# A change to a kernel

A Trainium2 kernel in Tile for eight cores. Each change is traced through the code before it is run; then its result is given, and at the end why.

## The inputs

From the reference program:

~~~python
D_MODEL = 1024
BATCH = 1
SEQ = 512
DEPTH = 1
DEC_BATCH = 1
DEC_SEQ = 1024
PAST_LEN = 128
HEAD_DIM = 64
H_A = 8
KV_A = 2
G_A = H_A // KV_A
H_B = 8
KV_B = 2
G_B = H_B // KV_B
D_A = H_A * HEAD_DIM
D_B = H_B * HEAD_DIM
D_MIX = D_A + D_B
IN_COLS = (H_A + 2 * KV_A + H_B + 2 * KV_B) * HEAD_DIM
WINDOW = 128
BLOCK = 128
KSPAN = BLOCK + 2 * WINDOW
NUM_BUCKETS = 32
MAX_DISTANCE = 128
GRID_W = 64
ROPE_THETA = 10000.0
AX_PAIRS = HEAD_DIM // 4
N_EXPERTS = 16
CAPACITY_FACTOR = 2
D_EXPERT = 512
D_PLE = 256
EPS = 1e-6
NEG = -1e30
kernel_name = "hymba_hybrid_encoder_ec_moe"
_drawn_inputs = setup_float32
def setup_float32(seed: int = 0) -> dict:
    key = jax.random.key(0)
    ks = jax.random.split(key, 24)
    f = jnp.float32
    def nrm(k, shape, scale):
        return jax.random.normal(k, shape, f) * scale
    def gain(k, shape):
        return 1.0 + 0.02 * jax.random.normal(k, shape, f)
    return {
        "x_prompt": nrm(ks[0], (BATCH, SEQ, D_MODEL), 1.0),
        "x_sample": nrm(ks[1], (DEC_BATCH, DEC_SEQ, D_MODEL), 1.0),
        "p_prompt": nrm(ks[2], (DEPTH, BATCH, SEQ, D_PLE), 1.0),
        "p_sample": nrm(ks[3], (DEPTH, DEC_BATCH, DEC_SEQ, D_PLE), 1.0),
        "g_attn": gain(ks[4], (DEPTH, D_MODEL)),
        "w_in": nrm(ks[5], (DEPTH, D_MODEL, IN_COLS), D_MODEL ** -0.5),
        "sink_a": nrm(ks[6], (DEPTH, H_A), 0.5),
        "rel_bias": nrm(ks[7], (NUM_BUCKETS, H_A), 0.5),
        "gq_b": gain(ks[8], (DEPTH, HEAD_DIM)),
        "gk_b": gain(ks[9], (DEPTH, HEAD_DIM)),
        "g_out_a": gain(ks[10], (DEPTH, D_A)),
        "g_out_b": gain(ks[11], (DEPTH, D_B)),
        "w_out": nrm(ks[12], (DEPTH, D_MIX, D_MODEL), D_MIX ** -0.5),
        "g_ffn": gain(ks[13], (DEPTH, D_MODEL)),
        "w_router": nrm(ks[14], (DEPTH, D_MODEL, N_EXPERTS), D_MODEL ** -0.5),
        "w_gate": nrm(ks[15], (DEPTH, N_EXPERTS, D_MODEL, D_EXPERT), D_MODEL ** -0.5),
        "w_up": nrm(ks[16], (DEPTH, N_EXPERTS, D_MODEL, D_EXPERT), D_MODEL ** -0.5),
        "w_down": nrm(ks[17], (DEPTH, N_EXPERTS, D_EXPERT, D_MODEL), D_EXPERT ** -0.5),
        "g_ple": gain(ks[18], (DEPTH, D_MODEL)),
        "w_ple_gate": nrm(ks[19], (DEPTH, D_MODEL, D_MODEL), D_MODEL ** -0.5),
        "w_ple_proj": nrm(ks[20], (DEPTH, D_PLE, D_MODEL), D_PLE ** -0.5),
        "g_final": gain(ks[21], (D_MODEL,)),
    }
def setup_float32(seed=0):
    import zlib
    import numpy as np
    out = dict(_drawn_inputs(seed))
    spreads = {}
    factors = {'sink_a': 8.0,
     'gq_b': 4.538,
     'gk_b': 4.208,
     'g_out_a': 4.457,
     'g_out_b': 4.335,
     'g_ffn': 4.518,
     'g_ple': 8.0,
     'g_final': 2.746}
    for name, (base, spread) in spreads.items():
        noise = np.random.default_rng([zlib.crc32(name.encode()), seed]).standard_normal(out[name].shape)
        drawn = base * np.exp(spread * noise) if base else spread * noise
        out[name] = __import__('jax').numpy.asarray(drawn.astype(out[name].dtype))
    for name, factor in factors.items():
        out[name] = (out[name] * factor).astype(out[name].dtype)
    return out
def setup_inputs():
    return {k: jnp.asarray(v).astype(jnp.bfloat16) for k, v in setup_float32(0).items()}
~~~

## The kernel

This version passes the check below. Parts that the changes do not touch are left out, as marked.

~~~python
import numpy as np
from contextlib import ExitStack
import concourse.bass as bass
from concourse import mybir
from concourse.libnrt import PhysicalAddress
from concourse.masks import make_identity
from concourse.replica_groups import get_dma_mask_from_physical, logical_to_physical_core_id
BF = mybir.dt.bfloat16
F16 = mybir.dt.float16
F32 = mybir.dt.float32
OP = mybir.AluOpType
AF = mybir.ActivationFunctionType
AX = mybir.AxisListType
NEG = -1e30
G8 = [list(range(8))]
EPS = 1e-6
def input_shard_spec():
    m = ("core_a", "core_b", "hbm")
    return {
        "x_prompt": (None, m, None),
        "x_sample": (None, m, None),
        "p_prompt": (None, None, m, None),
        "p_sample": (None, None, m, None),
        "w_gate": (None, m, None, None),
        "w_up": (None, m, None, None),
        "w_down": (None, m, None, None),
    }
def _t5_bucket(rel):
    n = np.abs(rel)
    ret = np.where(rel > 0, 16, 0)
    nf = np.maximum(n, 1).astype(np.float32)
    large = 8 + (np.log(nf / np.float32(8)) / np.float32(np.log(16.0)) * np.float32(8)).astype(np.int32)
    large = np.minimum(large, 15)
    return ret + np.where(n < 8, n, large)
# ... lines 35 to 59 left out
def kernel(tc, ins, outs):
    nc = tc.nc
    V, S, PE, GP, SY = nc.vector, nc.scalar, nc.tensor, nc.gpsimd, nc.sync
# ... lines 63 to 68 left out
    FD = nc.dram_tensor("f_dram", [8, 512], BF)
    pid_s = SY.partition_id()
    pid_g = GP.partition_id()
    with ExitStack() as st:
# ... lines 73 to 76 left out
        def C(shape, dt, name, pool=None):
            return (pool or cp).tile(shape, dt, name=name)
        ring, turn = ["pqpqp"], [0]
        def pm(dt=F32, k=None):
            if k is None:
                k = ring[0][turn[0] % len(ring[0])]
                turn[0] += 1
            if k == "a":
                return pacc(dt)
            return {"p": pmp, "q": pmq}[k].tile([128, 512] if dt == F32 else [128, 1024], dt, name="pm" + k)
        def pacc(dt=F32):
            return pap.tile([128, 512] if dt == F32 else [128, 1024], dt, name="pacc")
        class Exchange:
            def __init__(self, outs, n):
                self.cm = tc.collective(replica_groups=G8, shared_outs=outs, sems=n)
                with tc.high_priority():
                    self.cc = self.cm.__enter__()
                self.n, self.i = n, 0
            def send(self, pairs, kind="repeat"):
                sem, tot = self.cc.sems[self.i], 0
                with tc.high_priority():
                    for o, i, pat in pairs:
                        tot += self.cc.remote_dma_broadcast_einops(o, i, remote_sem=sem, **{kind: pat})
                    self.cc.wait_inc(sem, tot, acquire=[o for o, _, _ in pairs])
                self.i += 1
                if self.i == self.n:
                    self.cm.__exit__(None, None, None)
# ... lines 104 to 113 left out
        S.dma_start(out=gr[0:8, :], in_=ins["g_attn"][0].rearrange("(c p) -> c p", p=128))
# ... lines 115 to 143 left out
        V.tensor_tensor(out=pairm[:, 0, :], in0=id32[:, 0:64], in1=id32[:, 64:128], op=OP.add)
        V.tensor_copy(out=pairm[:, 1, :], in_=pairm[:, 0, :])
# ... lines 146 to 153 left out
        def rms_r(dst, ss, n, np_=128, late=False, over=1.0):
            w = ss.shape[-1]
            V.tensor_scalar(out=dst, in0=ss, scalar1=over**2 / n, scalar2=EPS * over**2, op0=OP.mult, op1=OP.add)
            i_ = GP.tensor_tensor(out=dst, in0=dst, in1=mhalf[0:np_, 0:w], op=OP.pow)
            if late:
                tc.keep_in_program_order(i_)
# ... lines 160 to 184 left out
        KB = C([128, 2, 8, 128], F16, "KB", sa)
        KHB = C([128, 2, 8, 128], F16, "KHB", sa)
        KBP = C([128, 2, 8, 64], F16, "KBP", at)
        KHBP = C([128, 2, 8, 64], F16, "KHBP", at)
        VBS = C([128, 8, 2, 130], F16, "VBS", sa)
        KA = C([128, 12, 2, 192], F16, "KA", sa)
        VAS = C([128, 10, 2, 130], F16, "VAS", sa)
        VP = C([128, 12, 2, 130], F16, "VP", at)
# ... lines 193 to 196 left out
        BT = C([128, 8, 384], BF, "BT", at)
# ... lines 198 to 208 left out
        V.tensor_copy(out=gT[:, 0:8], in_=pg[:, 0:8])
# ... lines 210 to 213 left out
        for hf in range(2):
# ... lines 215 to 218 left out
            xg = pw.tile([128, 512], F32, name="t1")[:].rearrange("p (c n) -> p c n", c=4)
# ... lines 220 to 226 left out
        xg = pw.tile([128, 512], F32, name="t1")[:].rearrange("p (c f n) -> p c f n", c=4, f=2)
        V.tensor_tensor(out=xg[:], in0=pt[:, 0:512].rearrange("p (c f n) -> p c f n", c=4, f=2),
                        in1=gT[:, 0:8].rearrange("p (f c) -> p c f", f=2).unsqueeze(3).to_broadcast([128, 4, 2, 64]), op=OP.mult)
        S.copy(xph[:], xg[:])
        V.tensor_tensor(out=xpl[:], in0=xg[:], in1=xph[:], op=OP.subtract)
        for t in (KHB, KHBP):
            for p0, p1, v in ((64, 128, 0.0), (64, 65, 1.0)):
                i_ = V.memset(t[p0:p1], v)
                tc.keep_in_program_order(i_)
        for k in "BA":
            GP.memset(Q2s[k][:, :, 64:128], 0.0)
# ... lines 238 to 240 left out
        def projS(a, b):
            pS = pm()
            for off, a0 in ((0, a), (256, b)) if b != a + 256 else ((0, a),):
                n = 512 if b == a + 256 else 256
                for c in range(8):
                    PE.matmul(pS[:, off : off + n], xh[:, c, :], win[:, c, a0 : a0 + n], start=(c == 0), stop=False)
                    PE.matmul(pS[:, off : off + n], xl[:, c, :], win[:, c, a0 : a0 + n], start=False, stop=(c == 7))
            vS = pa.tile([128, 512], F32, name="vS%d" % a)
            S.activation(vS[:], pS[:], AF.Copy, scale=rS[:, 0:1])
            return vS
        def projP(a, b):
            pP = pm()
            for c in range(8):
                for i, src in enumerate((xph, xpl)):
                    for j, a0 in enumerate((a, b)):
                        PE.matmul(pP[j * 64 : j * 64 + 64, 0:256], src[:, c % 4, c // 4, :], win[:, c, a0 : a0 + 256],
                                  start=(c == 0 and i == 0), stop=(c == 7 and i == 1))
            vP = pa.tile([128, 256], F32, name="vP%d" % a)
            S.activation(vP[:], pP[:, 0:256], AF.Copy, scale=rP[:, 0:1])
            return vP
        def normrope(val, p0, p1, H, i, nm, extra, dst):
            CT, ST = rope[nm]
# ... lines 263 to 266 left out
            sq = pw.tile([128, 512], F32, name="sq")[p0:p1, 0:w]
            S.activation(sq, val, AF.Square)
            ms = pw.tile([128, 8], F32, name="ms")[p0:p1, 0:H]
            V.reduce_sum(ms, sq.rearrange("p (h d) -> p h d", d=64), axis=AX.X)
            V.tensor_scalar(out=ms, in0=ms, scalar1=1.0 / 64 / extra**2, scalar2=EPS / extra**2, op0=OP.mult, op1=OP.add)
            GP.tensor_tensor(out=ms, in0=ms, in1=mhalf[p0:p1, 0:H], op=OP.pow)
            t1 = pw.tile([128, 512], F32, name="t1")[p0:p1, 0:w]
            t2 = pw.tile([128, 512], F32, name="t2")[p0:p1, 0:w]
            V.tensor_tensor(out=t1.rearrange("p (h d) -> p h d", d=64), in0=v3,
                            in1=CT[p0:p1, i, :].unsqueeze(1).to_broadcast([n, H, 64]), op=OP.mult)
            t24 = t2.rearrange("p (h j t) -> p h j t", j=32, t=2)
            for t in range(2):
                GP.tensor_tensor(out=t24[:, :, :, t], in0=v4[:, :, :, 1 - t],
                                 in1=ST[p0:p1, i, t, :].unsqueeze(1).to_broadcast([n, H, 32]), op=OP.mult)
            V.tensor_tensor(out=t1, in0=t1, in1=t2, op=OP.add)
            V.tensor_tensor(out=dst.rearrange("p (h d) -> p h d", d=64), in0=t1.rearrange("p (h d) -> p h d", d=64),
                            in1=ms.unsqueeze(2).to_broadcast([n, H, 64]), op=OP.mult)
        rope = {}
        for nm, cs in (("S", csS), ("P", csP)):
            CT = C([128, 2, 64], F32, "CT" + nm, pa)
            ST = C([128, 2, 2, 32], F32, "ST" + nm, pa)
            for i in range(2):
                g2 = gqk[:, i, :].rearrange("p (j t) -> p j t", t=2)
                GP.tensor_tensor(out=CT[:, i, :].rearrange("p (j t) -> p j t", t=2), in0=g2,
                                in1=cs[:, 0:32].unsqueeze(2).to_broadcast([128, 32, 2]), op=OP.mult)
                V.scalar_tensor_tensor(out=ST[:, i, 0, :], in0=g2[:, :, 1], scalar=-1.0, in1=cs[:, 32:64], op0=OP.mult, op1=OP.mult)
                GP.tensor_tensor(out=ST[:, i, 1, :], in0=g2[:, :, 0], in1=cs[:, 32:64], op=OP.mult)
# ... lines 294 to 303 left out
        KS_ = {k: C([128, 2, 192], F16, "KS" + k, pa) for k in "AB"}
        VS_ = C([128, 2, 2, 130], F16, "VSs", pa)
        VP_ = C([128, 2, 130], F16, "VPs", pa)
        kcP = pa.tile([128, 2, 128], F16, name="kcP")
        for k, p0 in (("B", 0), ("A", 64)):
            o = 0 if k == "B" else 256
            if k == "B":
                krS = pw.tile([128, 128], F32, name="krS")
                normrope(kvS[:, 0:128], 0, 128, 2, 1, "S", 1.0, krS[:])
                krP = pw.tile([128, 128], F32, name="krP")
                normrope(kvP[0:64, 0:128], 0, 64, 2, 1, "P", 1.0, krP[0:64, :])
                kvs, kvp = krS[:], krP[0:64, :]
            else:
                for src, vd in ((kvS[:].rearrange("p (k w g d) -> p k w g d", k=2, w=2, d=64)[:, :, 1], VS_[:]),
# ... lines 318 to 320 left out
                    GP.tensor_copy(out=hi, in_=src)
                    GP.tensor_tensor(out=lo, in0=src, in1=hi, op=OP.subtract)
                P4 = "R p g n -> S p R g n"
                xkv.send([(VBS[:], VS_[:, 0], P4)])
                kvs, kvp = kvS[:, 256:384], kvP[64:128, 0:128]
            kc = pw.tile([128, 2, 128], F16, name="kc")
            for src, dst in ((kvs, kc[:]), (kvp, kcP[p0 : p0 + 64])):
                k3 = src.rearrange("p (g d) -> p g d", d=64)
                V.tensor_copy(out=dst[:, :, 0:64], in_=k3)
                V.tensor_tensor(out=dst[:, :, 64:128], in0=k3, in1=dst[:, :, 0:64], op=OP.subtract)
            pk = pacc(F16)
            for g in range(2):
                PE.transpose(pk[:, g * 128 : (g + 1) * 128], kc[:, g, :], idh[:])
            for g in range(2):
                PE.transpose(pk[:, 256 + g * 64 : 256 + (g + 1) * 64], kcP[p0 : p0 + 64, g, :], idh[p0 : p0 + 64, p0 : p0 + 64])
            S.copy(KS_[k][:, :, 0:128], pk[:, 0:256].rearrange("p (g n) -> p g n", g=2))
            S.copy(KS_[k][:, :, 128:192], pk[:, 256:384].rearrange("p (g n) -> p g n", g=2))
            if k == "B":
                P5 = "R p g n -> S p g R n"
# ... lines 340 to 343 left out
        def head_of(u, t):
            return 4 * (u // 2) + (u % 2) + 2 * t
        mres = {}
        hold = [False]
        def fixed(i_):
            if hold[0]:
                tc.keep_in_program_order(i_)
        def maxpass(k, nm):
            smp = nm == "S"
# ... lines 353 to 356 left out
            mx = sm.tile([128, 8, 2], F32, name="mx" + k + nm)
            nm16 = sm.tile([128, 8], F16, name="nm16" + k + nm)
            q2 = sm.tile([128, 8, 128], F16, name="q2" + k) if smp else pc.tile([128, 2, 4, 64], F16, name="q2P" + k)
            esk = None if k == "B" else pool.tile([128, 8], F32, name="esk" + nm)
            mres[k + nm] = (q2, esk)
            for u in range(ng):
                if smp:
# ... lines 364 to 384 left out
                if u % 4 == 3:
                    us = slice(u - 3, u + 1)
                    if k == "B" and smp:
                        V.tensor_tensor(out=mx[:, us, 0], in0=mx[:, us, 0], in1=mx[:, us, 1], op=OP.max)
                    if k == "A":
# ... lines 390 to 406 left out
                    if k == "A":
                        dsk = sm.tile([128, 8], F32, name="dsk" + nm)
                        V.tensor_tensor(out=dsk[:, us], in0=(sink8 if smp else sinkP)[:, us], in1=nm16[:, us], op=OP.add)
                        S.activation(esk[:, us], dsk[:, us], AF.Exp)
                yield
        J = C([128, 128], BF, "J", at)
        GP.memset(J[:], 0.0)
        GP.affine_select(out=J[:], in_=J[:], compare_op=OP.not_equal, fill=1.0, base=-127, pattern=[[1, 128]], channel_multiplier=1)
        JA = C([128, 2, 128], BF, "JA", at)
        GP.memset(JA[:], 0.0)
        GP.tensor_copy(out=JA[:, 0, 0:64], in_=J[:, 0:64])
        GP.tensor_copy(out=JA[:, 1, 64:128], in_=J[:, 0:64])
# ... lines 419 to 423 left out
        GP.tensor_copy(out=sink8[:], in_=sb[:])
# ... lines 425 to 427 left out
        def qgroup(k):
# ... lines 429 to 435 left out
            for nm, val, H, q2 in (("S", qS, 8, Q2s[k]), ("P", qP, 4, Q2p[k])):
                w = H * 64
                qr = pw.tile([128, 512], F32, name="sq")[:, 0:w]
# ... lines 439 to 443 left out
                q1s = pw.tile([128, 8, 128], F16, name="q1s")[:, 0:H]
                S.copy(q1s[:, :, 0:64], q3)
                V.tensor_copy(out=q1s[:, :, 64:128], in_=q1s[:, :, 0:64])
                V.tensor_tensor(out=q2[:, :, 0:64], in0=q3, in1=q1s[:, :, 0:64], op=OP.subtract)
                pq = pm(F16)
                for h in range(H):
# ... lines 450 to 459 left out
        GP.tensor_copy(out=KHB[0:64], in_=KB[0:64])
        GP.tensor_copy(out=KHBP[0:64], in_=KBP[0:64])
# ... lines 462 to 465 left out
        def mainpass(k, nm):
            q2, esk = mres[k + nm]
            smp = nm == "S"
            ng = 8 if smp else 4
# ... lines 470 to 478 left out
            for gs in ((0,), (1,)) if smp else ((0, 1),):
                for t in range(nkt):
# ... lines 481 to 484 left out
                    for gi, g in enumerate(gs):
# ... lines 486 to 491 left out
                        else:
                            kw, khw, vw = (KWS, KHWS, VWS) if smp else (KWP, KHWP, VWP)
                            ks, kh = kw[:, g, t * 128 : t * 128 + n], khw[:, g, t * 128 : t * 128 + n]
                            vt = vw[0:n, t, g, :]
                        vts.append(vt)
                        so = stt[0:n, gi * w : gi * w + w]
                        q1 = Q1S[k][:, 4 * g : 4 * g + 4, :] if smp else Q1P[k][:, g]
# ... lines 499 to 503 left out
                        if k == "A":
                            nq = 128 if smp else 64
                            if not smp or t != 1:
                                PE.matmul(so, mrow[:, 0 if smp else 1, t * 128 : t * 128 + n], E0[:, 0:w], start=False, stop=False, skip_group_check=True)
                            for i in range(4):
# ... lines 509 to 511 left out
                    cnt[0] += 1
                    if k == "B" and smp:
                        e32, eh, el = esets[i_ % 4]
                    else:
                        e32 = pe.tile([128, 512], F32, name="e32")
                        eh = pe.tile([128, 512], F16, name="eh")
                        el = pe.tile([128, 512], F16, name="el")
                    S.activation(e32[0:n, :], stt[0:n, :], AF.Exp)
                    if i_ % 2 == 0:
                        S.activation(eh[0:n, :], stt[0:n, :], AF.Exp)
                    else:
                        V.tensor_copy(out=eh[0:n, :], in_=e32[0:n, :])
                    on_g = i_ % 5 in (0, 2, 4)
                    i_ = (GP if on_g else V).tensor_tensor(out=el[0:n, :], in0=e32[0:n, :], in1=eh[0:n, :], op=OP.subtract)
                    if on_g and pin[0]:
                        tc.keep_in_program_order(i_)
                        pin[0] -= 1
                    def av(gs=gs, t=t, n=n, eh=eh, el=el, vts=vts):
                        for i in range(4):
                            if smp:
                                u, vt = gs[0] * 4 + i, vts[0]
                            else:
                                u, vt = i, vts[i // 2]
                            a = accs[u // 3]
                            c0 = (u % 3) * 130
                            first = not seen[u // 3]
                            seen[u // 3] = True
                            m_ = PE.matmul(a[:, c0 : c0 + 129], eh[0:n, i * 128 : (i + 1) * 128], vt[:, 0:129], start=first, stop=False, skip_group_check=True)
                            if i == 0:
                                fixed(m_)
                            PE.matmul(a[:, c0 + 64 : c0 + 129], el[0:n, i * 128 : (i + 1) * 128], vt[:, 64:129], start=False, stop=(t == nkt - 1), skip_group_check=True)
                    late.append(av)
                    if len(late) > (2 if k == "B" and smp else 1):
                        late.pop(0)()
                    yield
            for av in late:
                av()
            b0 = 0 if k == "A" else 1
            op_ = oS[:, b0 * 512 : b0 * 512 + 512].rearrange("p (h d) -> p h d", d=64) if smp else oP[:, b0 * 256 : b0 * 256 + 256].rearrange("p (h d) -> p h d", d=64)
            for b in range(len(accs)):
                u0 = 3 * b
                nu = min(3, ng - u0)
                a3 = accs[b][:, 0 : 130 * nu].rearrange("p (u d) -> p u d", d=130)
                la = pe.tile([128, 3, 64], F32, name="la")
                S.copy(la[:, 0:nu], a3[:, :, 0:64])
                den = pe.tile([128, 4], F32, name="den")
                if esk is not None:
                    V.tensor_tensor(out=den[:, 0:nu], in0=a3[:, :, 128], in1=esk[:, u0 : u0 + nu], op=OP.add)
                    V.reciprocal(den[:, 0:nu], den[:, 0:nu])
                else:
                    V.reciprocal(den[:, 0:nu], a3[:, :, 128])
                V.tensor_tensor(out=la[:, 0:nu], in0=a3[:, :, 64:128], in1=la[:, 0:nu], op=OP.add)
                V.tensor_tensor(out=op_[:, u0 : u0 + nu, :], in0=la[:, 0:nu], in1=den[:, 0:nu].unsqueeze(2).to_broadcast([128, nu, 64]), op=OP.mult)
        sc = stR.enter_context(tc.sbuf_pool(name="at2S", bufs=1, side="right"))
        KWS = C([128, 2, 384], F16, "KWS", sc)
        KHWS = C([128, 2, 384], F16, "KHWS", sc)
        VWS = C([128, 3, 2, 130], F16, "VWS", sc)
        i_ = GP.memset(KHWS[64:128], 0.0)
        tc.keep_in_program_order(i_)
        GP.memset(KHWS[64:65], 1.0)
        SY.dma_start(out=mrow[:].rearrange("p a n -> p (a n)"), in_=m_t[bass.ds(pid_s, 1), :, :].rearrange("o a n -> o (a n)").to_broadcast([128, 768]))
        i_ = GP.tensor_copy(out=KWS[:].rearrange("p g (s n) -> p g s n", s=3), in_=KA[:, bass.ds(pid_g + 1, 3), :, 0:128].rearrange("p s g n -> p g s n"))
        GP.tensor_copy(out=KHWS[0:64], in_=KWS[0:64])
        GP.tensor_copy(out=wo[0:1, 0, 0:1], in_=KWS[0:1, 0, 0:1])
        SY.dma_start(out=wo[:], in_=ins["w_out"][0].rearrange("(c p) n -> p c n", p=128))
        SY.dma_start(out=wr[:], in_=ins["w_router"][0].rearrange("(c p) n -> p c n", p=128))
        pin[0] = 5
        mBS, nBS = maxpass("B", "S"), mainpass("B", "S")
        qA = qgroup("A")
        for _ in range(2):
            next(qA)
        for _ in range(4):
            next(mBS)
        hold[0] = True
        for i in range(4):
            ring[0] = "q"
            next(mBS, 0)
            next(qA, 0)
            ring[0] = "p"
            for _ in range(2):
                next(nBS)
            if i == 2:
                GP.tensor_copy(out=VWS[:], in_=VAS[:, bass.ds(pid_g, 3)])
        hold[0] = False
        ring[0] = "q"
        for _ in mBS:
            pass
# ... lines 599 to 602 left out
        V.tensor_copy(out=gT[:, 8:16], in_=pg[:, 8:16])
# ... lines 604 to 626 left out
        U = C([128, 128], BF, "U")
# ... lines 628 to 631 left out
        def split_t(src, hi, lo, n=4):
            pt = pm()
            for c in range(n):
                i_ = PE.transpose(pt[:, c * 128 : (c + 1) * 128], src[:, c * 128 : (c + 1) * 128], id32[:])
                if behind[0]:
                    tc.keep_in_program_order(i_)
                    behind[0] = False
            S.copy(hi, pt[:, 0 : n * 128])
            V.tensor_tensor(out=lo, in0=pt[:, 0 : n * 128], in1=hi, op=OP.subtract)
        xdone = {"S": xs, "P": xp}
        ogP = []
        def post(k, nm):
            i = 0 if k == "A" else 1
            if nm == "S":
                sl = slice(i * 512, i * 512 + 512)
                og = pog.tile([128, 512], F32, name="og")
# ... lines 648 to 652 left out
                for f in range(2):
                    fs = slice(f * 512, (f + 1) * 512)
                    pS = pm()
                    for c in range(4 * i, 4 * i + 4):
                        i_ = PE.matmul(pS[:], mh[:, c * 128 : c * 128 + 128], wo[:, c, fs], start=(c == 4 * i), stop=False)
                        if k == "A" and f == 1 and c == 4 * i:
                            tc.keep_in_program_order(i_)
                        PE.matmul(pS[:], ml[:, c * 128 : c * 128 + 128], wo[:, c, fs], start=False, stop=(c == 4 * i + 3))
                    V.scalar_tensor_tensor(out=x1S[:, fs], in0=pS[:], scalar=r[:, 0:1], in1=xdone["S"][:, fs], op0=OP.mult, op1=OP.add)
                    yield
                xdone["S"] = x1S
            else:
                sl = slice(i * 256, i * 256 + 256)
                if not ogP:
                    ogP.append(pog.tile([128, 512], F32, name="og"))
# ... lines 668 to 673 left out
                for c in range(4 * i, 4 * i + 4):
                    for j, src in enumerate((mph, mpl)):
                        for f in range(2):
                            i_ = PE.matmul(pP[f * 64 : f * 64 + 64, :], src[:, c * 64 : c * 64 + 64], wo[:, c, f * 512 : f * 512 + 512],
                                      start=(c == 4 * i and j == 0), stop=(c == 4 * i + 3 and j == 1))
                            if behind[0]:
                                tc.keep_in_program_order(i_)
                                behind[0] = False
                V.scalar_tensor_tensor(out=x1P[:], in0=pP[:], scalar=r[:, 0:1], in1=xdone["P"][:], op0=OP.mult, op1=OP.add)
                xdone["P"] = x1P
        def route(nm, pool):
            n = 128 if nm == "S" else 64
            if nm == "S":
                xg = oS
                r1 = rowr(x1S[:], [(0, 512), (512, 1024)], 1024, "r1S", False, True)
                for f in range(2):
                    fs = slice(f * 512, (f + 1) * 512)
                    V.tensor_tensor(out=xg[:, fs], in0=x1S[:, fs], in1=gfb[:, fs], op=OP.mult)
                    split_t(xg[:, fs], mh[:, fs], ml[:, fs])
                    yield
            else:
                xg = oP
                r1 = rowr(x1P[:], [(0, 512)], 1024, "r1P", True)
                V.tensor_tensor(out=xg[:], in0=x1P[:], in1=gfP[:], op=OP.mult)
                split_t(xg[:], mph[:], mpl[:])
                yield
            pr = pm()
            for c in range(8):
                for i in range(2):
                    if nm == "S":
                        lhs = (mh, ml)[i][:, c * 128 : c * 128 + 128]
                    else:
                        o = (c % 4) * 128 + (c // 4) * 64
                        lhs = (mph, mpl)[i][:, o : o + 64]
                    PE.matmul(pr[0:n, 0:16], lhs, wr[:, c, :], start=(c == 0 and i == 0), stop=(c == 7 and i == 1))
            yield
            lg = pool.tile([128, 16], F32, name="rlg" + nm)
            V.tensor_scalar(out=lg[0:n, :], in0=pr[0:n, 0:16], scalar1=r1[0:n, 0:1], scalar2=None, op0=OP.mult)
            mx = pool.tile([128, 1], F32, name="rmx" + nm)
            V.reduce_max(mx[0:n, :], lg[0:n, :], axis=AX.X, negate=True)
            ex = pool.tile([128, 16], F32, name="rex" + nm)
            sx = pool.tile([128, 1], F32, name="rsx" + nm)
            S.activation(ex[0:n, :], lg[0:n, :], AF.Exp, bias=mx[0:n, 0:1], accum_out=sx[0:n, :])
            V.reciprocal(sx[0:n, :], sx[0:n, :])
            aff = pool.tile([128, 16], F32, name="aff" + nm)
            V.tensor_scalar(out=aff[0:n, :], in0=ex[0:n, :], scalar1=sx[0:n, 0:1], scalar2=None, op0=OP.mult)
            pk = pool.tile([128, 3, 16], BF, name="pk" + nm)
            V.tensor_copy(out=pk[0:n, 0, :], in_=aff[0:n, :])
            V.tensor_tensor(out=aff[0:n, :], in0=aff[0:n, :], in1=pk[0:n, 0, :], op=OP.subtract)
            V.tensor_copy(out=pk[0:n, 1, :], in_=aff[0:n, :])
            V.tensor_tensor(out=pk[0:n, 2, :], in0=aff[0:n, :], in1=pk[0:n, 1, :], op=OP.subtract)
            c0 = 0 if nm == "S" else 128
            pkp = pm(BF)
            PE.transpose(pkp[0:48, 0:n], pk[0:n].rearrange("p a b -> p (a b)"), idb[0:n, 0:n])
            V.tensor_copy(out=pkT[:, c0 : c0 + n], in_=pkp[0:48, 0:n])
            S.activation((hbS if nm == "S" else hbP)[:], xg[:], AF.Copy, scale=r1[:, 0:1])
        stC = st.enter_context(ExitStack())
        pc = stC.enter_context(tc.sbuf_pool(name="at2", bufs=1))
        pe = stC.enter_context(tc.sbuf_pool(name="ew", bufs=3))
        pog = stC.enter_context(tc.sbuf_pool(name="og", bufs=1))
        KWP = C([128, 2, 320], F16, "KWP", pc)
        KHWP = C([128, 2, 320], F16, "KHWP", pc)
        VWP = C([128, 3, 2, 130], F16, "VWP", pc)
        VB2 = C([128, 4, 2, 130], F16, "VB2", pc)
        VWt = C([128, 6, 2, 130], F16, "VWt", pc)
        def tablesP():
            GP.memset(KHWP[64:128], 0.0)
            GP.memset(KHWP[64:65], 1.0)
            GP.tensor_copy(out=KWP[:].rearrange("p g (s n) -> p g s n", s=5), in_=KA[:, bass.ds(pid_g, 5), :, 128:192].rearrange("p s g n -> p g s n"))
            GP.tensor_copy(out=KHWP[0:64], in_=KWP[0:64])
            GP.memset(VWt[64:128, 5], 0.0)
            GP.tensor_copy(out=VWt[64:128, 0:5], in_=VP[64:128, bass.ds(pid_g, 5)])
            vw6 = VWt[64:128].rearrange("p (s t) g n -> p s t (g n)", t=2)
            vb8 = VP[0:64, 2:10].rearrange("p (s t) g n -> p s t (g n)", t=2)
            for t in range(2):
                SY.dma_start(out=VB2[t * 64 : t * 64 + 64].rearrange("p s g n -> p s (g n)"), in_=vb8[:, :, t, :])
                SY.dma_start(out=VWP[t * 64 : t * 64 + 64].rearrange("p s g n -> p s (g n)"), in_=vw6[:, :, t, :])
        def drain(*gens):
            for g in gens:
                for _ in g:
                    pass
        def mix(a, b, na=1, nb=1):
            a, b = iter(a), iter(b)
            la = lb = True
            while la or lb:
                for _ in range(na):
                    la = la and next(a, 0) is None
                for _ in range(nb):
                    lb = lb and next(b, 0) is None
        def chain(*fs):
            for f in fs:
                yield from f()
        def urgent(g):
            while True:
                old, ring[0] = ring[0], "q"
                with tc.high_priority():
                    r = next(g, 0)
                ring[0] = old
                if r is not None:
                    return
                yield
# ... lines 775 to 787 left out
        for e in range(2):
            SY.dma_start(out=wg[:, e], in_=ins["w_gate"][0, e].rearrange("(c p) n -> p c n", p=128))
            SY.dma_start(out=wu[:, e], in_=ins["w_up"][0, e].rearrange("(c p) n -> p c n", p=128))
        GP.tensor_copy(out=selB[:], in_=sel[:].unsqueeze(2).to_broadcast([48, 2, 128]))
        GP.memset(U[:], 1.0)
        GP.affine_select(out=U[:], in_=U[:], compare_op=OP.is_gt, fill=0.0, base=0, pattern=[[1, 128]], channel_multiplier=-1)
        for i, v in enumerate((1.0, -1.0)):
            GP.memset(cst[:, i : i + 1], v)
        GP.tensor_copy(out=dup[:], in_=idh[:].rearrange("p (h n) -> p h n", h=2).unsqueeze(2).to_broadcast([128, 2, 2, 64]))
        GP.iota(io[:], [[1, 128]], base=0, channel_multiplier=0, allow_small_or_imprecise_dtypes=True)
        tablesP()
# ... lines 799 to 804 left out
        ATS = C([48, 8, 128], BF, "ATS", mo)
        ATP = C([48, 8, 64], BF, "ATP", mo)
# ... lines 807 to 818 left out
        xs_.send([(hS[:], hbS[:], "R p f -> S p R f")])
        my = C([128, 24], F32, "my", pd)
        rk16 = C([128, 2, 24], F16, "rk16", pd)
        rbS = C([128, 2, 1024], F32, "rbS", pd)
        rbP = C([128, 2, 512], F32, "rbP", pd)
        def columns(nm):
            pmy = pm()
            n, c0 = (8, 0) if nm == "S" else (4, 16)
            for t in range(n):
                lhs = ATS[:, t, :] if nm == "S" else ATP[:, 2 * t : 2 * t + 2, :]
                PE.matmul(pmy[:, 2 * t : 2 * t + 2], lhs, sel[:], start=(t == 0), stop=(t == n - 1), skip_group_check=True)
            V.tensor_copy(out=my[:, c0 : c0 + 2 * n], in_=pmy[:, 0 : 2 * n])
            V.tensor_copy(out=rk16[:, 1, c0 : c0 + 2 * n], in_=my[:, c0 : c0 + 2 * n])
            for e in range(2):
                for f in range(2 if nm == "S" else 1):
# ... lines 834 to 838 left out
        def count(col, lhs, rhs):
            i, col = (1, col - 16) if col >= 16 else (0, col)
            PE.matmul(prk[i][:, col : col + 1], lhs, rhs, start=state[i], stop=False, skip_group_check=True)
            state[i] = False
        def direct(eng, row, col, N, nt, J, e, base):
            M = pw.tile([128, N], F16, name="M%d" % N)
# ... lines 845 to 848 left out
            Z = pw.tile([128, 128], F16, name="Z%d" % N)
# ... lines 850 to 858 left out
        has = [pd.tile([128, 1024], F16, name="Ha%d" % i)[:] for i in range(2)] + [oh16[:, 0:1024], oh16[:, 1024:2048]]
        zas = [mh[:], ml[:]]
        hvs = [x[:].rearrange("p a b c -> p (a b c)").bitcast(F16)[:, i * 1024 : i * 1024 + 1024] for x in (GtS, xTS) for i in range(2)]
        hvs += [pd.tile([128, 1024], F16, name="Hv%d" % i)[:] for i in range(2)]
        NP = 4
# ... lines 864 to 871 left out
        def rankS():
# ... lines 873 to 875 left out
            for J in range(2):
                for e in (1, 0):
                    H, q = has[2 * J + e], 2 * J + e
                    S.activation(H[:, J * 128 : 1024], rbS[:, e, J * 128 : 1024], AF.Sign, bias=my[:, q : q + 1], scale=-1.0)
                    S.activation(H[:, J * 128 : 1024], H[:, J * 128 : 1024], AF.Relu, scale=-1.0, accum_out=rsum[:, q : q + 1])
            for e in (1, 0):
                T = zas[e].rearrange("p (t n) -> p t n", t=8)
                for J in range(NP):
                    GP.tensor_scalar(out=T[:, J], in0=blk(rbS[:, e], J), scalar1=my[:, 2 * J + e : 2 * J + e + 1], scalar2=None, op0=OP.is_equal)
                GP.tensor_tensor(out=T[:, 0:NP], in0=T[:, 0:NP], in1=U[:].unsqueeze(1).to_broadcast([128, NP, 128]), op=OP.mult)
            nv = 0
            for J in range(2, 7):
                for e in (1, 0):
                    q = 2 * J + e
                    H = hvs[nv % 6]
                    nv += 1
                    c0 = (J if J < NP else J + 1) * 128
                    V.tensor_scalar(out=H[:, c0:1024], in0=rbS[:, e, c0:1024], scalar1=my[:, q : q + 1], scalar2=0.0,
                                    op0=OP.is_gt, op1=OP.add, accum_out=rsum[:, q : q + 1])
                    for I in range(J + 1, 8):
                        count(2 * I + e, blk(H, I), mone)
# ... lines 897 to 899 left out
                    if J == 4:
                        for I in range(NP, 8):
                            u = 2 * I + e
                            V.scalar_tensor_tensor(out=blk(zas[e], I), in0=blk(rbS[:, e], I), scalar=my[:, u : u + 1], in1=U[:],
                                                   op0=OP.is_gt, op1=OP.mult, accum_out=rsd[:, u : u + 1])
                            count(u, blk(zas[e], I), mone)
                        if e == 0:
                            GP.tensor_tensor(out=krk[:, 2 * NP : 16], in0=krk[:, 2 * NP : 16], in1=rsd[:, 2 * NP : 16], op=OP.add)
                    if J == 6:
                        for I in range(NP):
                            count(2 * I + e, blk(zas[e], I), one)
                    yield
            V.tensor_tensor(out=rsum[:], in0=rsum[:], in1=krk[:], op=OP.add)
            V.tensor_tensor(out=rkf[:], in0=prk[0][:, 0:16], in1=rsum[:], op=OP.add)
            for q in range(16):
                (GP if q % 4 == 3 else V).tensor_scalar(out=SlS[:, q // 2, q % 2, :], in0=io[:], scalar1=rkf[:, q : q + 1], scalar2=None, op0=OP.is_equal)
            yield
        pB, pA = post("B", "P"), post("A", "P")
        for _ in range(2):
            for g in (pB, pA):
                with tc.high_priority():
                    next(g)
        mix(urgent(rankS()), chain(lambda: pB, lambda: pA, lambda: route("P", pd)), 1, 1)
        for c in range(8):
            p1 = pm(k="q")
            for t in range(8):
                PE.matmul(p1[:, 0:256], hS[:, t, c * 128 : c * 128 + 128], SlS[:, t].rearrange("p e n -> p (e n)"), start=(t == 0), stop=(t == 7))
            (S.copy if c % 2 else V.tensor_copy)(xTS[:, c, :, :], p1[:, 0:256].rearrange("p (e n) -> p e n", e=2))
        pgt = pacc()
        for t in range(8):
            for e in range(2):
                PE.matmul(pgt[:, e : e + 1], SlS[:, t, e, :], rk16[:, 1, 2 * t + e : 2 * t + e + 1], start=(t == 0 and e == 0), stop=(t == 7), skip_group_check=True)
        V.tensor_copy(out=gtS[:], in_=pgt[:, 0:2])
        for q in range(2):
            pt = pacc(F16)
            for i in range(8):
                PE.transpose(pt[:, i * 128 : (i + 1) * 128], SlS[:, (q * 8 + i) // 2, i % 2, :], idh[:])
            S.copy(GtS[:, q * 4 : q * 4 + 4].rearrange("p t e n -> p (t e n)"), pt[:])
        ring[0] = "p"
        xp_ = Exchange([ATP[:], hP[:]], 2)
        xp_.send([(ATP[:], pkT[:, 128:192], "R p f -> S p R f")])
        xp_.send([(hP[:], hbP[:], "R p f -> S p R f")])
        stC.close()
        stA.close()
        p4 = st.enter_context(tc.sbuf_pool(name="ph4", bufs=1))
        wd = C([128, 2, 4, 1024], BF, "wd", p4)
        wpg = wo
        wpp = C([128, 2, 1024], BF, "wpp", p4)
        psS = C([128, 256], BF, "psS", p4)
        psP = C([64, 256], BF, "psP", p4)
        gfin = C([128, 1024], BF, "gfin", p4)
        gfinP = C([128, 512], BF, "gfinP", p4)
        with tc.high_priority():
            GP.tensor_copy(out=wd[0:1, :, 0, 0:1], in_=my[0:1, 0:2].unsqueeze(2))
        for e in range(2):
            SY.dma_start(out=wd[:, e], in_=ins["w_down"][0, e].rearrange("(c p) n -> p c n", p=128))
        SY.dma_start(out=wpg[:], in_=ins["w_ple_gate"][0].rearrange("(c p) n -> p c n", p=128))
        SY.dma_start(out=wpp[:], in_=ins["w_ple_proj"][0].rearrange("(c p) n -> p c n", p=128))
        SY.dma_start(out=psS[:], in_=ins["p_sample"][0, 0])
        SY.dma_start(out=psP[:], in_=ins["p_prompt"][0, 0])
        SY.dma_start(out=gfin[:], in_=ins["g_final"][:].unsqueeze(0).to_broadcast([128, 1024]))
        for f in range(2):
            SY.dma_start(out=gfinP[f * 64 : f * 64 + 64, :], in_=ins["g_final"][f * 512 : f * 512 + 512].unsqueeze(0).to_broadcast([64, 512]))
        p5 = st.enter_context(tc.sbuf_pool(name="ph5", bufs=1))
        p4w = st.enter_context(tc.sbuf_pool(name="ph4w", bufs=2))
        yS = C([128, 2, 1024], BF, "yS", p5)
        yP = C([128, 1024], BF, "yP", p5)
        def glu(pg_, pu_, dst, k):
            th = oP if k == "p" else p4w.tile([128, 512], F32, name="th")
            S.activation(th[:], pg_[:], AF.Tanh, scale=0.5)
            V.scalar_tensor_tensor(out=th[:], in0=th[:], scalar=1.0, in1=pg_[:], op0=OP.add, op1=OP.mult)
            ab = hbP if k == "p" else p4w.tile([128, 512], BF, name="ab")
            V.scalar_tensor_tensor(out=ab[:], in0=th[:], scalar=0.5, in1=pu_[:], op0=OP.mult, op1=OP.mult)
            pt = pm(BF, k)
            for c in range(4):
                PE.transpose(pt[:, c * 128 : (c + 1) * 128], ab[:, c * 128 : (c + 1) * 128], idb[:])
            S.copy(dst, pt[:, 0:512])
        acts = []
        for e in range(2):
            ps = []
            for w_ in (wg, wu):
                p1 = pm(k="qa"[e])
                for c in range(8):
                    PE.matmul(p1[:], xTS[:, c, e, :], w_[:, e, c, :], start=(c == 0), stop=(c == 7))
                ps.append(p1)
            aT = p5.tile([128, 512], BF, name="aT%d" % e)
            glu(ps[0], ps[1], aT[:], "a")
            acts.append(aT)
        ring[0] = "p"
        columns("P")
        prk[1] = pm()
        for J in range(4):
            for e in range(2):
                direct(V, rbP[:, e, :], my[:, 16 + 2 * J + e : 17 + 2 * J + e], 512, 4, J, e, 16)
        V.tensor_copy(out=rk16[:, 0, 16:24], in_=prk[1][:, 0:8])
        pdup = pm()
# ... lines 996 to 998 left out
        V.tensor_copy(out=rk2[:].rearrange("p a b c -> p (a b c)"), in_=pdup[:, 0:32])
        for h in range(2):
            V.tensor_tensor(out=SlP[:].rearrange("p (t h) e n -> p t h e n", h=2)[:, :, h],
                            in0=io[:, 0:64].unsqueeze(1).unsqueeze(1).to_broadcast([128, 4, 2, 64]),
                            in1=rk2[:, h, 0, :].rearrange("p (t e) -> p t e", e=2).unsqueeze(3).to_broadcast([128, 4, 2, 64]), op=OP.is_equal)
        stD.close()
        p6 = st.enter_context(tc.sbuf_pool(name="ph6", bufs=1, side="right"))
# ... lines 1006 to 1014 left out
        rcS = p6.tile([128, 2, 8, 512], BF, name="rcS")
# ... lines 1016 to 1037 left out
        V.tensor_copy(out=gtP[0:64, :], in_=pgt[0:64, 0:1])
        V.tensor_copy(out=gtP[64:128, :], in_=pgt[64:128, 1:2])
# ... lines 1040 to 1052 left out
        GP.tensor_copy(out=x1Ph, in_=x1P[:])
        GP.tensor_tensor(out=x1Pl, in0=x1P[:], in1=x1Ph, op=OP.subtract)
        xb = p4w.tile([128, 1024], BF, name="xb")
        xbT = p5.tile([128, 8, 128], BF, name="xbT")
        def sumS(f):
            fs = slice(f * 512, (f + 1) * 512)
            pz = pm(k="q")
            for r in range(8):
                PE.matmul(pz[:], idb[:], rcS[:, f, r, :], start=(r == 0), stop=(r == 7))
            V.tensor_tensor(out=x1S[:, fs], in0=pz[:], in1=x1S[:, fs], op=OP.add)
            S.copy(xb[:, fs], x1S[:, fs])
        def turnS(f):
            pt = pacc(BF)
            for c in range(4):
                cc = f * 4 + c
                PE.transpose(pt[:, c * 128 : (c + 1) * 128], xb[:, cc * 128 : (cc + 1) * 128], idb[:])
            V.tensor_tensor(out=xbT[:, 4 * f : 4 * f + 4, :], in0=pt[:, 0:512].rearrange("p (c n) -> p c n", c=4),
                            in1=gT[:, 8 + 4 * f : 12 + 4 * f].unsqueeze(2).to_broadcast([128, 4, 128]), op=OP.mult)
        ps = []
        for w_ in (wg, wu):
            p1 = pm(k="p")
            for c in range(8):
                for e in range(2):
                    PE.matmul(p1[e * 64 : e * 64 + 64, :], xTP[:, c, e * 64 : e * 64 + 64], w_[:, e, c, :], start=(c == 0), stop=(c == 7))
            ps.append(p1)
        aTP = C([128, 512], BF, "aTP", p5)
        glu(ps[0], ps[1], aTP[:], "p")
# ... lines 1080 to 1083 left out
        V.tensor_scalar(out=r2[:, 0:1], in0=r2[:, 0:1], scalar1=0.5, scalar2=None, op0=OP.mult)
        for f in range(2):
            fs = slice(f * 512, (f + 1) * 512)
            py = pm(k="p")
            for c in range(4):
                for e in range(2):
                    i_ = PE.matmul(py[e * 64 : e * 64 + 64, :], aTP[:, c * 128 + e * 64 : c * 128 + e * 64 + 64], wd[:, e, c, fs], start=(c == 0), stop=(c == 3))
                    if f == 0 and c == 0 and e == 0:
                        tc.keep_in_program_order(i_)
            V.tensor_scalar(out=yP[:, fs], in0=py[:], scalar1=gtP[:, 0:1], scalar2=None, op0=OP.mult)
        turnS(1)
# ... lines 1095 to 1102 left out
        for a_, b_ in cuts:
# ... lines 1104 to 1108 left out
            for c in range(2):
                PE.matmul(pq[:, 0:n], ppT[:, c, 0:128], wpp[:, c, fs], start=(c == 0), stop=(c == 1))
            th = p4w.tile([128, 512], F32, name="th")
            S.activation(th[:, 0:n], pz[:, 0:n], AF.Tanh, scale=r2[:, 0:1])
            V.scalar_tensor_tensor(out=th[:, 0:n], in0=th[:, 0:n], scalar=1.0, in1=pq[:, 0:n], op0=OP.add, op1=OP.mult)
            V.scalar_tensor_tensor(out=x1S[:, fs], in0=th[:, 0:n], scalar=0.5, in1=x1S[:, fs], op0=OP.mult, op1=OP.add)
        pt = pacc()
        for c in range(4):
            cs_ = slice(c * 128, c * 128 + 128)
            for j, src in enumerate((x1Ph, x1Pl)):
                PE.matmul(pt[:, cs_], src[:, cs_], idb[:], start=(c == 0 and j == 0), stop=False, skip_group_check=True)
        for c in range(4):
            cs_ = slice(c * 128, c * 128 + 128)
# ... lines 1122 to 1127 left out
        xbP = p5.tile([128, 4, 2, 64], BF, name="xbP")
        V.tensor_tensor(out=xbP[:], in0=pt[:, 0:512].rearrange("p (c f n) -> p c f n", c=4, f=2),
                        in1=gT[:, 8:16].rearrange("p (f c) -> p c f", f=2).unsqueeze(3).to_broadcast([128, 4, 2, 64]), op=OP.mult)
        obS = xs
        for f in range(2):
            fs = slice(f * 512, (f + 1) * 512)
            i_ = V.scalar_tensor_tensor(out=obS[:, fs], in0=x1S[:, fs], scalar=r3[:, 0:1], in1=gfin[:, fs], op0=OP.mult, op1=OP.mult)
            tc.keep_in_program_order(i_)
        i_ = V.tensor_tensor(out=x1P[:], in0=pz[:], in1=x1P[:], op=OP.add)
        tc.keep_in_program_order(i_)
        cm = tc.collective(replica_groups=G8, shared_outs=[sdS[:, 0], sdS[:, 1], OPt], sems=3)
        with tc.high_priority():
# ... lines 1140 to 1164 left out
        for a_, b_ in halves:
            pz = pm()
            for c in range(8):
                for f in range(2):
                    PE.matmul(pz[f * 64 : f * 64 + 64, 0:256], xbP[:, c % 4, c // 4, :], wpg[:, c, f * 512 + a_ : f * 512 + b_], start=(c == 0), stop=(c == 7))
            zs.append(pz)
            if a_ == 0:
                pp = pm()
                i_ = PE.matmul(pp[:, 0:1], pair, ss[:, 0:1], start=True, stop=True)
                tc.keep_in_program_order(i_)
                r2 = C([128, 1], F32, "r2P")
                rms_r(r2[:], pp[:, 0:1], 1024.0, late=True, over=2.0)
        pqP = pacc()
        for c in range(2):
            for f in range(2):
                PE.matmul(pqP[f * 64 : f * 64 + 64, :], ppT[:, c, 128:192], wpp[:, c, f * 512 : f * 512 + 512], start=(c == 0), stop=(c == 1))
        th = p4w.tile([128, 512], F32, name="th")
        obP = xp
        for i, (a_, b_) in enumerate(halves):
            hs = slice(a_, b_)
            pz = zs[i]
            S.activation(th[:, hs], pz[:, 0:256], AF.Tanh, scale=r2[:, 0:1])
            V.scalar_tensor_tensor(out=th[:, hs], in0=th[:, hs], scalar=1.0, in1=pqP[:, hs], op0=OP.add, op1=OP.mult)
            V.scalar_tensor_tensor(out=x1P[:, hs], in0=th[:, hs], scalar=0.5, in1=x1P[:, hs], op0=OP.mult, op1=OP.add)
        for i, (a_, b_) in enumerate(halves):
            S.activation(junk[:, a_:b_], x1P[:, a_:b_], AF.Square, accum_out=ss[:, 1 + i : 2 + i])
        V.tensor_tensor(out=th[:], in0=x1P[:], in1=gfinP[:], op=OP.mult)
# ... lines 1192 to 1196 left out
        V.tensor_scalar(out=obP[:, 0:256], in0=th[:, 0:256], scalar1=r3[:, 0:1], scalar2=None, op0=OP.mult)
# ... lines 1198 to 1206 left out
~~~

## The check

Each version is built for the chip and then run in the instruction-level simulator with its race detector on. The run must end, and the outputs must be finite and agree with the reference within bounds. A version can fail by a data race, a semaphore race, a deadlock, NaN or inf, wrong values, a read of memory that it has not written, or a refusal by the build. The simulator fills memory that was never written with NaN and refuses most reads of bytes that still belong to an earlier tile. Tile gives a tile its slot at its first write; tiles of one tag take their slots in the order in which the code first writes them, while other ready work may be reordered; a deadlock over slots is found when the kernel is built. The race detector takes semaphore waits and drains, with what follows from them, as order. Queue order serves between TensorE's matmuls and transposes, except in the row-tile case below; on another engine it does not order a compute instruction's write after an earlier compute instruction's read, whatever the distance. It also counts as data races, when nothing orders them, two engines on one PSUM bank and 32-partition quadrant, reads included; two matmuls from different row tiles of one tiling mode into one bank and quadrant; and two Pool instructions in which different Q7 cores both read or both write the same 16 partitions, the cores being counted from each operand's start partition. A wait on an engine's compute instruction covers its earlier compute instructions. Most reads of SBUF or PSUM bytes last written under another tensor's name are refused, padding included.

## Change 1, to the kernel above

~~~diff
--- before.py
+++ after.py
@@ -714,14 +714,17 @@
             ex = pool.tile([128, 16], F32, name="rex" + nm)
             sx = pool.tile([128, 1], F32, name="rsx" + nm)
             S.activation(ex[0:n, :], lg[0:n, :], AF.Exp, bias=mx[0:n, 0:1], accum_out=sx[0:n, :])
-            V.reciprocal(sx[0:n, :], sx[0:n, :])
+            pins = [V.reciprocal(sx[0:n, :], sx[0:n, :])]
             aff = pool.tile([128, 16], F32, name="aff" + nm)
-            V.tensor_scalar(out=aff[0:n, :], in0=ex[0:n, :], scalar1=sx[0:n, 0:1], scalar2=None, op0=OP.mult)
+            pins.append(V.tensor_scalar(out=aff[0:n, :], in0=ex[0:n, :], scalar1=sx[0:n, 0:1], scalar2=None, op0=OP.mult))
             pk = pool.tile([128, 3, 16], BF, name="pk" + nm)
-            V.tensor_copy(out=pk[0:n, 0, :], in_=aff[0:n, :])
-            V.tensor_tensor(out=aff[0:n, :], in0=aff[0:n, :], in1=pk[0:n, 0, :], op=OP.subtract)
-            V.tensor_copy(out=pk[0:n, 1, :], in_=aff[0:n, :])
-            V.tensor_tensor(out=pk[0:n, 2, :], in0=aff[0:n, :], in1=pk[0:n, 1, :], op=OP.subtract)
+            pins.append(V.tensor_copy(out=pk[0:n, 0, :], in_=aff[0:n, :]))
+            pins.append(V.tensor_tensor(out=aff[0:n, :], in0=aff[0:n, :], in1=pk[0:n, 0, :], op=OP.subtract))
+            pins.append(V.tensor_copy(out=pk[0:n, 1, :], in_=aff[0:n, :]))
+            pins.append(V.tensor_tensor(out=pk[0:n, 2, :], in0=aff[0:n, :], in1=pk[0:n, 1, :], op=OP.subtract))
+            if nm == "S":
+                for i_ in pins:
+                    tc.keep_in_program_order(i_)
             c0 = 0 if nm == "S" else 128
             pkp = pm(BF)
             PE.transpose(pkp[0:48, 0:n], pk[0:n].rearrange("p a b -> p (a b)"), idb[0:n, 0:n])
@@ -951,6 +954,7 @@
         gfinP = C([128, 512], BF, "gfinP", p4)
         with tc.high_priority():
             GP.tensor_copy(out=wd[0:1, :, 0, 0:1], in_=my[0:1, 0:2].unsqueeze(2))
+            GP.tensor_copy(out=wpp[0:1, :, 0:1], in_=my[0:1, 0:2].unsqueeze(2))
         for e in range(2):
             SY.dma_start(out=wd[:, e], in_=ins["w_down"][0, e].rearrange("(c p) n -> p c n", p=128))
         SY.dma_start(out=wpg[:], in_=ins["w_ple_gate"][0].rearrange("(c p) n -> p c n", p=128))
~~~

### Trace

1. The hunks in order.
 - Hunk 1, `route`: the six V instructions from `V.reciprocal(sx...)` to the write of `pk[0:n, 2, :]` keep their operands, and their returned instructions go into the list `pins`. For `nm == "S"` a loop then calls `tc.keep_in_program_order(i_)` on each of the six. Tiles involved: `sxS`/`affS`/`pkS` (tags `rsxS`, `affS`, `pkS`). No shape changes.
 - Hunk 2, after `gfinP` is declared: one new `GP.tensor_copy` under `tc.high_priority()` writes `wpp[0:1, :, 0:1]` from `my[0:1, 0:2].unsqueeze(2)`. It touches pool `ph4` tile `wpp` and `my` in `pd`.

2. Hunk 1, arithmetic. Are the six results altered? The order written is the same: `sx = 1/sx`; `aff = ex*sx`; `pk0 = bf(aff)`; `aff -= pk0`; `pk1 = bf(aff)`; `pk2 = aff - pk1`. With n = 128 for S, `aff` is [128,16] and `pk` is [128,3,16]. For P, n = 64, the loop is skipped and only a Python list is filled. The operands are character for character those removed, so no value moves.

3. Hunk 1, Python. Does a name clash? `pins` is new in the printed part of `route`. The loop variable `i_` becomes local to `route`, and no printed line of `route` reads an outer `i_`; the inner loop over matmuls uses `i`. The matmul loop `for i in range(2)` has ended before. `pins[0]` comes from `V.reciprocal`. The printed code pins what V's `memset`, `tensor_tensor` and `scalar_tensor_tensor` return, and no printed line pins a `reciprocal`; a builder that returned nothing there would stop the build, but nothing printed points to that.

4. Hunk 1, order. Can pinning create a cycle? Each pin asks that the instruction stay where the code writes it. The six form a chain already: `aff` reads `sx`, `pk0` reads `aff`, the subtract reads `pk0`, `pk1` reads `aff`, `pk2` reads `pk1`. Pinning them among themselves adds nothing.
 - Against other instructions, an edge from earlier code to later code agrees with every data edge, which also runs from earlier to later code.
 - The pins are called only after all six exist, whereas other printed pins follow their instruction directly. If the call referred to the last instruction emitted, the first pin would face `pk2`. How the call records its edge is not shown; the calls are made in program order, with nothing emitted between, and the name states program order.

5. Could a pinned V instruction wait for a slot held by something behind it? `pr = pm()` was first written by the router matmuls and is read by the unpinned `lg` before the first pin. Of the pinned six, two first-write a tile: `affS` and `pkS`. The S route's tags carry `nm`, so the later P tiles `affP` and `pkP` do not share them. The next PSUM tile `pkp` is written by TensorE after `pk2`, and slots of one tag are taken in code order. An earlier instruction never needs a slot freed by a later one here. The call site of `route("S", ...)` is in lines left out, so which neighbours it has on V is not visible; program order holds for whichever they are.

6. Do the pins remove a wait? The six keep their data dependences, and an ordering edge only adds. The same-engine chain on V still needs semaphores: the Trainium skill's VectorE page says that the drain does not make a read-after-write safe on one engine. Those waits come from the tracked accesses of `sx`, `aff` and `pk`, which are unchanged.

7. Hunk 2, legality. `wpp` is [128, 2, 1024] BF, so `wpp[0:1, :, 0:1]` is [1, 2, 1], at element offsets 0 and 1024. `my` is [128, 24] F32; `my[0:1, 0:2].unsqueeze(2)` is [1, 2, 1]. The shapes match. Both are SBUF, so the PSUM ban on GpSimd does not apply. F32 to BF is a cast in a copy, and partition 0 starts both operands.

8. Hunk 2, source. Who wrote `my[0:1, 0:2]`? `columns("S")` does: `V.tensor_copy(out=my[:, c0 : c0 + 2 * n], ...)` with c0 = 0, n = 8 covers columns 0..15. Its call is not printed, but `rankS` uses `my[:, q : q + 1]` for q = 0 as bias, and `mix(urgent(rankS()), ...)` precedes hunk 2. So the bytes exist under the name `my`. The next writer, `columns("P")`, takes columns 16..23, disjoint from the read.

9. Hunk 2, destination. First write of `wpp` moves from `SY.dma_start(out=wpp[:], ...)` to the GP copy. Does a first write to 2 elements leave the rest of the slot unguarded? The slot belongs to the whole tile and is granted at the first write, after earlier tiles over it are released. The DMA overlaps the copy's bytes, a write after a write on different processors, so it waits for the copy's completion, and a wait on that covers what the copy itself waited for. After the DMA all 2 x 1024 columns on 128 partitions hold `w_ple_proj`; the two stray values at columns 0 of each plane are overwritten before `PE.matmul(pq..., wpp[:, c, fs]...)`, which waits on the DMA.

10. Values: if the DMA ran first, `wpp[0,0,0]` would hold a `my` value and the PLE projection would be off. The copy is written above the DMA, so the dependence runs copy to DMA.

11. Pool neighbours. The copy before it writes `wd[0:1, :, 0, 0:1]` and reads the same `my` bytes. The skill's GPSIMD page warns that consecutive Pool instructions do not order different cores. Both copies touch only partition 0, so core 0 serves both, and they write different tiles. No cross-core pair arises.

12. Can the high-priority copy hang the Pool queue? It needs `my` and the release of whatever lay under `wpp`. The pools closed by `stC.close()` and `stA.close()` have their accessors earlier in the code; none depends on `wpp`. An earlier-code Pool accessor of those tiles cannot be scheduled behind the copy, because the slot is given only after the release, and the release depends on all accessors. On the SY queue the wpp DMA waits for a copy needing only earlier code, so later loads such as `psS` are at most delayed.

13. Space: no tile was added and no shape grew.

14. Forecast. The riskiest new access is the early first write of `wpp` over old slots; it closes on the slot being granted only after earlier tiles over it are released, and the later `SY.dma_start(out=wpp[:], ...)` rewrites the two stray values. The remaining doubt is how the late pin calls are recorded, which no printed line shows to be harmful. A pass is expected.

Verdict before the run: it passes the check (chance of passing: 85 in 100).

### Result

The version deadlocked.

~~~text
concourse.bass_interp.DeadlockException: Deadlock detected!
Core 0, ins I-1632, InstReciprocal from kernel.py::717 deadlocked waiting for instruction I-1639, InstTensorTensor from kernel.py::724 to start in instruction I-1632
Core 0, ins I-1634, InstTensorScalarPtr from kernel.py::719 deadlocked waiting for instruction I-1632, InstReciprocal from kernel.py::717 to complete in instruction I-1634
Core 0, ins I-1634, InstTensorScalarPtr from kernel.py::719 deadlocked waiting for instruction I-1639, InstTensorTensor from kernel.py::724 to start in instruction I-1634
Core 0, ins I-1636, InstTensorCopy from kernel.py::721 deadlocked waiting for instruction I-1634, InstTensorScalarPtr from kernel.py::719 to complete in instruction I-1636
Core 0, ins I-1636, InstTensorCopy from kernel.py::721 deadlocked waiting for instruction I-1639, InstTensorTensor from kernel.py::724 to start in instruction I-1636
Core 0, ins I-1637, InstTensorTensor from kernel.py::722 deadlocked waiting for instruction I-1634, InstTensorScalarPtr from kernel.py::719 to complete in instruction I-1637
Core 0, ins I-1637, InstTensorTensor from kernel.py::722 deadlocked waiting for instruction I-1636, InstTensorCopy from kernel.py::721 to complete in instruction I-1637
Core 0, ins I-1637, InstTensorTensor from kernel.py::722 deadlocked waiting for instruction I-1639, InstTensorTensor from kernel.py::724 to start in instruction I-1637
Core 0, ins I-1638, InstTensorCopy from kernel.py::723 deadlocked waiting for instruction I-1637, InstTensorTensor from kernel.py::722 to complete in instruction I-1638
Core 0, ins I-1638, InstTensorCopy from concourse/kernel
~~~

## Why change 1 failed

Another version passed the same check. Against the failing version:

~~~diff
--- before.py
+++ after.py
@@ -556,7 +556,9 @@
                 S.copy(la[:, 0:nu], a3[:, :, 0:64])
                 den = pe.tile([128, 4], F32, name="den")
                 if esk is not None:
-                    V.tensor_tensor(out=den[:, 0:nu], in0=a3[:, :, 128], in1=esk[:, u0 : u0 + nu], op=OP.add)
+                    i_ = V.tensor_tensor(out=den[:, 0:nu], in0=a3[:, :, 128], in1=esk[:, u0 : u0 + nu], op=OP.add)
+                    if not smp and b == 0:
+                        tc.keep_in_program_order(i_)
                     V.reciprocal(den[:, 0:nu], den[:, 0:nu])
                 else:
                     V.reciprocal(den[:, 0:nu], a3[:, :, 128])
@@ -714,17 +716,14 @@
             ex = pool.tile([128, 16], F32, name="rex" + nm)
             sx = pool.tile([128, 1], F32, name="rsx" + nm)
             S.activation(ex[0:n, :], lg[0:n, :], AF.Exp, bias=mx[0:n, 0:1], accum_out=sx[0:n, :])
-            pins = [V.reciprocal(sx[0:n, :], sx[0:n, :])]
+            V.reciprocal(sx[0:n, :], sx[0:n, :])
             aff = pool.tile([128, 16], F32, name="aff" + nm)
-            pins.append(V.tensor_scalar(out=aff[0:n, :], in0=ex[0:n, :], scalar1=sx[0:n, 0:1], scalar2=None, op0=OP.mult))
+            V.tensor_scalar(out=aff[0:n, :], in0=ex[0:n, :], scalar1=sx[0:n, 0:1], scalar2=None, op0=OP.mult)
             pk = pool.tile([128, 3, 16], BF, name="pk" + nm)
-            pins.append(V.tensor_copy(out=pk[0:n, 0, :], in_=aff[0:n, :]))
-            pins.append(V.tensor_tensor(out=aff[0:n, :], in0=aff[0:n, :], in1=pk[0:n, 0, :], op=OP.subtract))
-            pins.append(V.tensor_copy(out=pk[0:n, 1, :], in_=aff[0:n, :]))
-            pins.append(V.tensor_tensor(out=pk[0:n, 2, :], in0=aff[0:n, :], in1=pk[0:n, 1, :], op=OP.subtract))
-            if nm == "S":
-                for i_ in pins:
-                    tc.keep_in_program_order(i_)
+            V.tensor_copy(out=pk[0:n, 0, :], in_=aff[0:n, :])
+            V.tensor_tensor(out=aff[0:n, :], in0=aff[0:n, :], in1=pk[0:n, 0, :], op=OP.subtract)
+            V.tensor_copy(out=pk[0:n, 1, :], in_=aff[0:n, :])
+            V.tensor_tensor(out=pk[0:n, 2, :], in0=aff[0:n, :], in1=pk[0:n, 1, :], op=OP.subtract)
             c0 = 0 if nm == "S" else 128
             pkp = pm(BF)
             PE.transpose(pkp[0:48, 0:n], pk[0:n].rearrange("p a b -> p (a b)"), idb[0:n, 0:n])
~~~

The fault is the loop `for i_ in pins: tc.keep_in_program_order(i_)`, which runs only after all six V instructions have been emitted.

The message shows the edges it produced. I-1632 (`V.reciprocal`), I-1634, I-1636 and I-1637 each wait for I-1639, the final `V.tensor_tensor` writing `pk[0:n, 2, :]`, "to start". The deciding rule comes from the message: a pin called late ties its instruction to one traced after it, not to its predecessor. That the call takes the engine's latest instruction at call time is likely, but its body is not printed.

The data chain runs the other way. I-1634 reads `sx` from I-1632, I-1636 and I-1637 read `aff`, I-1638 reads the reduced `aff`, and by the code I-1639 reads `aff` and `pk[0:n, 1, :]`. So I-1639 needs I-1632 complete, while I-1632 needs I-1639 started. That is a cycle. The printed message breaks off at I-1638, so the lines for I-1639 are not shown.

The repair hunk in `route` restores six plain calls and drops `pins` and its loop. The backward edges disappear, so this is a cure. The data dependences that order the chain stay. The repair's other hunk pins one `den` add in `mainpass` directly after it is emitted and touches no instruction of the cycle.

On a chip. The build stops while the instructions are being ordered, so no program exists and nothing reaches a chip.

The trace in hindsight. Step 4 failed. It raised the exact question, "If the call referred to the last instruction emitted, the first pin would face `pk2`", then closed it on "the name states program order". That is an argument from a name. Its other premise, "an edge from earlier code to later code agrees with every data edge", assumed the direction that the message contradicts.

Step 4's "Pinning them among themselves adds nothing" was false for the same reason: the pins added edges back from I-1639. Step 5 ended on "program order holds for whichever they are", which carried the same unproved reading of the call to the neighbours on V. Step 6 is right that the pins remove no wait, but it did not ask whether an added edge can close a cycle with the data edges it joins. Step 14 repeated the doubt and still forecast a pass.

The printed code gave the sign: each other printed call of `keep_in_program_order`, such as those after `V.memset(t[p0:p1], v)` or inside `fixed(m_)`, comes before the next instruction is emitted. Only the new loop defers calls, the first of them past five more V instructions. Step 4 noted this contrast ("other printed pins follow their instruction directly") and did not act on it.

The other places hold: the early `wpp` copy of steps 7 to 12 remains in the version that passed.

To carry over. When a change collects instructions and calls `tc.keep_in_program_order` on them later, check which instruction was traced last at the moment of each call, and whether that one depends on the pinned one.
